# A change to a kernel

A Trainium2 kernel in raw Bass. Each change is traced through the code before it is run; then its result is given, and at the end why.

## The inputs

From the reference program:

~~~python
D_MODEL = 1024
BATCH = 1
SEQ = 256
DEPTH = 2
D_MIX = D_MODEL
N_MIXERS = 4
GROUP_W = D_MIX // N_MIXERS
MLA_HEADS = 4
MLA_V = GROUP_W // MLA_HEADS
MLA_NOPE = MLA_V
MLA_ROPE = MLA_NOPE // 2
MLA_Q_RANK = D_MODEL // 4
MLA_KV_RANK = D_MODEL // 8
ROPE_THETA = 10000.0
MAX_START = 4096
CONV_CH = GROUP_W
CONV_K = 3
GMLP_GROUPS = 4
GMLP_CHUNK = 128
NSA_HEADS = 4
NSA_DH = GROUP_W // NSA_HEADS
CMP_LEN = 32
CMP_STRIDE = 16
CMP_HIDDEN = 4 * NSA_DH
SEL_LEN = 64
N_SELECT = 16
WINDOW = 512
Q_BLOCK = 128
FORCE_SCORE = 1e4
D_FF = 7 * D_MODEL // 2
N_EXPERTS = 8
TOP_K = 2
EPS = 1e-6
NEG = -1e30
IN_SIZES = (MLA_Q_RANK, MLA_KV_RANK, MLA_ROPE,
            CONV_CH, CONV_CH, CONV_CH,
            GROUP_W, GROUP_W,
            NSA_HEADS * NSA_DH,
            NSA_DH, NSA_DH, NSA_DH, NSA_DH, NSA_DH, NSA_DH,
            NSA_HEADS * 3)
D_IN = sum(IN_SIZES)
kernel_name = 'hybrid_mla_conv_gmlp_nsa_moe'
~~~

The reference program's inputs, by name, type and shape:

~~~text
x: float32 [1, 256, 1024]
positions: int32 [1, 256]
attn_norm: float32 [2, 1024]
w_in: float32 [2, 1024, 2348]
mla_q_norm: float32 [2, 256]
mla_w_uq: float32 [2, 256, 384]
mla_kv_norm: float32 [2, 128]
mla_w_ukv: float32 [2, 128, 512]
conv_w: float32 [2, 3, 256]
gmlp_ln: float32 [2, 256]
gmlp_w_s: float32 [2, 4, 128, 128]
gmlp_b_s: float32 [2, 4, 128]
nsa_pe_k: float32 [2, 32, 64]
nsa_w1_k: float32 [2, 2048, 256]
nsa_w2_k: float32 [2, 256, 64]
nsa_pe_v: float32 [2, 32, 64]
nsa_w1_v: float32 [2, 2048, 256]
nsa_w2_v: float32 [2, 256, 64]
group_norm: float32 [2, 4, 256]
w_o: float32 [2, 1024, 1024]
ffn_norm: float32 [2, 1024]
dense_w_gate: float32 [1, 1024, 3584]
dense_w_up: float32 [1, 1024, 3584]
dense_w_down: float32 [1, 3584, 1024]
moe_router: float32 [1, 1024, 8]
moe_w_gate: float32 [1, 8, 1024, 3584]
moe_w_up: float32 [1, 8, 1024, 3584]
moe_w_down: float32 [1, 8, 3584, 1024]
final_norm: float32 [1024]
~~~

## The kernel

This version passes the check below. Parts that the changes do not touch are left out, as marked.

~~~python
from contextlib import ExitStack
import concourse.bass as bass
from concourse import mybir
ALU = mybir.AluOpType
ACT = mybir.ActivationFunctionType
F32 = mybir.dt.float32
F32R = mybir.dt.float32r
I32 = mybir.dt.int32
AX_X = mybir.AxisListType.X
P = 128
EPS = 1e-6
NEG = -1e30
TINY = 1.2e-38
NOPE, ROPE, HEADS = 64, 32, 4
QK = NOPE + ROPE
HALF = ROPE // 2
# ... lines 17 to 24 left out
W = 512
RING = 3
PARTS = 3
def hybrid_trunk(nc, x, positions, rope_inv, attn_norm, w_in, mla_q_norm, mla_w_uq, mla_kv_norm, mla_w_ukv,
# ... lines 29 to 31 left out
    _, SEQ, D = x.shape
    L = attn_norm.shape[0]
    NB = SEQ // P
    KT = D // P
# ... lines 36 to 38 left out
    E = moe_w_gate.shape[1]
    GW = D // 4
# ... lines 41 to 43 left out
    assert NB == 2 and L == 2 and KT == 8 and FF % W == 0 and E == 8
# ... lines 45 to 47 left out
    assert END == D_IN
    IN_CHUNKS = [(c, min(W, D_IN - c)) for c in range(0, D_IN, W)]
    NIN = len(IN_CHUNKS)
    MIX = NIN + 4
    assert MIX % RING == 0
# ... lines 53 to 57 left out
    AT = {piece: j for j, piece in enumerate(ORDER)}
    assert PIECES % (2 * RING) == 0 and PIECES % PARTS == 0
    chunk_mix = [0, MIX]
    WIDE = 2 * W
    MOE_CHUNKS = [(c, min(WIDE, FF - c)) for c in range(0, FF, WIDE)]
# ... lines 63 to 79 stand in the diff
    STEP_NARROW = [NARROW[a] for a, _ in STEPS]
    assert [a for a, c in STEPS if c == MC - 1] == list(range(E))
    MOE_ORDER = []
    for m in range(M + 1):
        if m < M:
# ... lines 85 to 88 left out
    assert len(MOE_ORDER) == E * PIECES
    MOE_AT = {piece: j for j, piece in enumerate(MOE_ORDER)}
    def last_piece(part, m):
        return MOE_AT[part, m, STEP_CHUNK[m][1] // (W // 2) - 1]
# ... lines 93 to 95 left out
    assert len(WIDE_J) == (E - NARROWS) * PIECES
# ... lines 97 to 99 left out
    def rounds_before(a, low=False):
        return sum((1 if NARROW[i] else 2) for i in range(a) if not (low and NARROW[i]))
    def rows_before(a):
        return sum((FEW if NARROW[i] else SLOTS) for i in range(a))
    def outs_before(a):
        return max([e + 1 for e in range(a) if NARROW[e] == NARROW[a]], default=0)
    def parks_before(a):
        return sum((2 if NARROW[i] else 1) for i in range(a))
    row_at, rows = {}, 0
    for name, n in (("attn", L * KT), ("ffn", L * KT), ("q", L * QR // P), ("kv", L * KVR // P),
                    ("group", L * KT), ("bs", L * 4), ("pe_k", L * 16), ("pe_v", L * 16)):
        row_at[name] = rows
        rows += n
    assert rows <= P
    with ExitStack() as ctx:
        def sb(name, shape, dt=F32):
            return ctx.enter_context(nc.sbuf_tensor(name, shape, dt))
        def sem(name):
            return ctx.enter_context(nc.semaphore(name))
        bank = [ctx.enter_context(nc.psum_tensor(f"bank{i}", [P, W], F32)) for i in range(8)]
        with nc.sbuf_tensor("ring_l", [P, RING, KT * W], F32R) as ring_l:
            pass
        ring = sb("ring", [P, RING, KT * W])
        with nc.sbuf_tensor("more", [P, KT * W // 2], F32) as more:
            pass
        with nc.sbuf_tensor("more_l", [P, KT * W // 2], F32R) as more_l:
            pass
        ln_row = sb("ln_row", [P, L, GW])
        cw_row = sb("cw_row", [P, L, 3 * GW])
        with nc.sbuf_tensor("most", [P, 2, KT * W // 2], F32) as most:
            pass
        with nc.sbuf_tensor("most_l", [P, 2, KT * W // 2], F32R) as most_l:
            pass
# ... lines 133 to 137 left out
        def tsb(name, shape):
            return temporary.enter_context(nc.sbuf_tensor(name, shape, F32))
# ... lines 140 to 142 left out
        with nc.sbuf_tensor("rt", [P, 4, NB, HEADS + 1, HALF], F32) as rt:
            pass
        conv_k = tsb("conv_k", [P, 3, NB, GW])
        with nc.sbuf_tensor("mask_r", [P, 3, P], F32R) as mask_r:
            pass
# ... lines 148 to 150 left out
        in_h = projecting.enter_context(nc.sbuf_tensor("in_h", [P, 2, KT * W // 2], F32R))
        in_l = projecting.enter_context(nc.sbuf_tensor("in_l", [P, 2, KT * W // 2], F32R))
        pxl = projecting.enter_context(nc.sbuf_tensor("pxl", [P, KT, SEQ], F32R))
# ... lines 154 to 164 left out
        behind = tsb("behind", [P, NB * (HEADS + 1) * QK + NB * HEADS * QK + NB * HEADS * DH + 4 * NB * (HEADS + 1) * HALF])
        junk = tsb("junk", [P, D])
        temporary.close()
        part_h = sb("part_h", [P, PARTS, KT * W // 2], F32R)
        with nc.sbuf_tensor("part_in", [P, PARTS, KT * W // 2], F32) as part_in:
            pass
        part_l = sb("part_l", [P, PARTS, KT * W // 2], F32R)
        xh = sb("xh", [P, KT, SEQ], F32R)
        xl = sb("xl", [P, KT, SEQ], F32R)
        hTh = sb("hTh", [P, NB, W], F32R)
        hTl = sb("hTl", [P, NB, W], F32R)
        sg = sb("sg", [P, NB, W])
        with nc.sbuf_tensor("fetch_3", [P, D], F32) as fetch_3:
            pass
        xn = sb("xn", [P, KT, FEW])
        hTn = sb("hTn", [P, W])
        pad = sb("pad", [P, 672])
        h = sb("h", [P, NB, D])
        with nc.sbuf_tensor("first", [P, 2, 2 * W], F32R) as first:
            pass
        xs = sb("xs", [P, NB, D])
        xs_flat = xs[:, :, :].rearrange("p b n -> p (b n)")
        nq5, nkk = NB * (HEADS + 1) * QK, NB * HEADS * QK
        q5 = xs_flat[:, 0:nq5].rearrange("p (b h d) -> p b h d", b=NB, h=HEADS + 1)
        kk = xs_flat[:, nq5:nq5 + nkk].rearrange("p (b h d) -> p b h d", b=NB, h=HEADS)
        with nc.sbuf_tensor("pxh", [P, KT, SEQ], F32R) as pxh:
            pass
        xT = sb("xT", [P, KT, SEQ])
        y = sb("y", [P, NB, D])
# ... lines 194 to 204 left out
        iota_s = sb("iota_s", [P, P])
# ... lines 206 to 215 left out
        fin_row = sb("fin_row", [P, D])
# ... lines 217 to 220 left out
        with nc.sbuf_tensor("fetch_2", [P, D], F32) as fetch_2:
            pass
# ... lines 223 to 249 left out
        okey = sb("okey", [P, 2, E])
# ... lines 251 to 257 left out
        place = sb("place", [P, E])
# ... lines 259 to 267 left out
        col = sb("col", [P, 3 * NB])
        gm = sb("gm", [P, NB, P])
        gg = sb("gg", [P, NB, P])
        ggT = sb("ggT", [P, NB, P])
        w_r4 = gm[:, :, :].rearrange("p b t -> p (b t)").rearrange("p (k n) -> p k n", k=KT)
        margin = gg[:, :, 0:E * E].rearrange("p b (e f) -> p b e f", f=E)
        beats = ggT[:, :, 0:E * E].rearrange("p b (e f) -> p b e f", f=E)
        lgT = ggT[:, :, :].rearrange("p b t -> p (b t)")
# ... lines 276 to 281 left out
        parked = nc.dram_tensor("parked", [rows_before(E - 1), D], F32).ap()
        fetched = [xT[:, 0:KT // 2, :].rearrange("p k t -> p (k t)"), xT[:, KT // 2:, :].rearrange("p k t -> p (k t)"),
                   fetch_2[:, :], fetch_3[:, :]]
        hid = y[:, 1, :].rearrange("p (s n) -> p s n", s=2)
        ye = y[:, 0, :]
# ... lines 287 to 395 left out
        s_gm = sem("slot_matrices_ready")
# ... lines 397 to 408 left out
        m_hT = sem("moe_hidden_turned")
        m_hTh = sem("moe_hidden_turned_high")
        m_hTl = sem("moe_hidden_turned_low")
        m_first = sem("first_slot_matrix_ready")
        m_gm = sem("moe_slot_matrices_ready")
# ... lines 414 to 418 left out
        m_ye = sem("moe_out_ready")
        m_ysp = sem("moe_scattered")
# ... lines 421 to 451 left out
        assert E * PIECES % (MOE_SLOTS * DENSE_ROUNDS) == 0
# ... lines 453 to 476 left out
        LAST = M - 1
        def halves(m):
            return STEP_CHUNK[m][1] // W
        def turn_at(m, half):
            if m == LAST:
                return MOE_AT[2, m - 1, 1]
# ... lines 483 to 497 stand in the diff
                assert STEP_OF[WIDE_AT[WIDE_AT.index(e) - 2], MC - 1] < m
            if e > 1 and NARROW[e]:
                assert STEP_OF[NARROW_AT[NARROW_AT.index(e) - 1], MC - 1] <= m
        WIDE_BEFORE = [max([i for i in range(m) if not STEP_NARROW[i]], default=0) for m in range(M)]
        assert not STEP_NARROW[GATES_STEP + 1]
# ... lines 503 to 506 left out
        OUT_AT = {last_piece(2, STEP_OF[e, MC - 1]): e for e in range(E)}
        EARLY = PARTS
        OUT_PARTS = ((0, 0, D), (1, 0, W), (1, W, W))
# ... lines 510 to 535 left out
        small(fin_row[:, :], final_norm.rearrange("(o n) -> o n", o=1).to_broadcast([P, D]))
        SMALL = 16 * len(small_loads)
        UNITS = [(kind, b, hs) for kind in range(3) for b, hs in ((0, (0, 1, 2, 3)), (1, (0, 1)), (1, (2, 3)))]
# ... lines 539 to 546 left out
        def _(sp):
# ... lines 548 to 564 left out
            def load_mixer(l):
# ... lines 566 to 583 left out
                for c in range(0, D, W):
                    load(q, tiled(q), w_o[l, :, c:c + W].rearrange("(k p) n -> p k n", p=P))
                    q += 1
            def load_ffn(f, l, wg, wu, wd, g=0):
                for j, (part, n, hh) in enumerate(ORDER):
# ... lines 589 to 594 left out
                    if part < 2:
                        src = (wg, wu)[part][hh * D // 2:(hh + 1) * D // 2, n * W:(n + 1) * W]
# ... lines 597 to 602 left out
            def load_experts():
                expert = [0] * E
                for j, (part, m, i) in enumerate(MOE_ORDER):
                    a, (c, n) = STEPS[m][0], STEP_CHUNK[m]
                    if a and (part, m, i) == (0, STEP_OF[a, 0], 0):
# ... lines 608 to 651 left out
        def _(pool):
# ... lines 653 to 658 left out
            for t, v in ((ident, 0.0), (amask, 0.0), (tri, 1.0), (ones, 1.0), (neghalf, -0.5), (hidR, 0.0),
                         (vcd, 0.0), (pc, 0.0), (shift, 0.0), (carry, 0.0), (cmask, 0.0), (cvalid, 1.0),
                         (cnt, 1.0)):
                ap = t[tuple(slice(None) for _ in t.shape)]
# ... lines 663 to 685 left out
            for r, a in enumerate(RANK_AT):
                pool.memset(rank_at[:, r:r + 1], float(a))
                pool.memset(row_at_rank[:, r:r + 1], float(rows_before(a)))
            pool.tensor_copy(iota_s[:, :], iota_i[:, :]).then_inc(s_const, 1)
# ... lines 690 to 711 left out
            for e in range(E - 1):
                pool.wait_ge(m_ye, e + 1)
                if NARROW[e]:
                    for side in range(2):
                        pool.dma_start(parked[rows_before(e):rows_before(e + 1), side * W:(side + 1) * W],
                                       ye[side * FEW:(side + 1) * FEW, 0:W]).then_inc(m_park, 16)
                else:
                    pool.dma_start(parked[rows_before(e):rows_before(e + 1), :], ye).then_inc(m_park, 16)
# ... lines 720 to 729 left out
        def _(pe):
            def mm(o, lhsT, rhs, start, stop):
                return nc.tensor.matmul(o, lhsT, rhs, start=start, stop=stop)
# ... lines 733 to 790 left out
            def project(l):
                for j, (c, n) in enumerate(IN_CHUNKS):
# ... lines 793 to 796 left out
                    for hh in range(2):
# ... lines 798 to 810 left out
                        for b in range(NB):
                            m = NB * j + b
                            if m >= 4 and hh == 0:
                                done = NIN * l + (m - 4) // 2 + 1
                                pe.wait_ge(s_pea if m % 2 == 0 else s_pev, done)
# ... lines 816 to 919 left out
            def scores(l, n):
                kind, b, hs = UNITS[n]
# ... lines 922 to 951 left out
            def values(l, n):
                kind, b, hs = UNITS[n]
                pe.wait_ge(s_tc, l * NU + n + 1)
                for j, hd in enumerate(hs):
                    o = bank[OUT_BANK[kind]][:, b * GW + hd * DH:b * GW + (hd + 1) * DH]
                    for kb in range(b + 1):
# ... lines 958 to 960 left out
                        i = mm(o, probT[:, n % 2, c:c + P], v, kb == 0, kb == b)
# ... lines 962 to 1009 left out
            def output_part(l, b, j, ks):
# ... lines 1011 to 1014 left out
                for k in ks:
# ... lines 1016 to 1018 left out
                    i = mm(bank[WO_BANK[b][j]][:, :], xT[:, k, b * P:(b + 1) * P], tile[:, k, :],
# ... lines 1020 to 1033 left out
            def ffn(f, blocks, c=0, g=0):
# ... lines 1035 to 1040 left out
                def piece(j):
# ... lines 1042 to 1044 left out
                    if part < 2:
# ... lines 1046 to 1051 left out
                        for b in range(blocks):
                            for k in range(4):
                                if blocks == 2 and j < 2 and b == 0 and k % 2 == 0:
                                    pe.wait_ge(s_xl, 2 * j + k // 2 + 1)
                                ks, xs_ = slice(k * W, (k + 1) * W), slice(b * P, (b + 1) * P)
# ... lines 1057 to 1059 left out
                    else:
                        if hh == 0:
                            pe.wait_ge(s_hTl, c * FS + (n + 1))
                        for b in range(blocks):
                            for k in range(2):
                                for side in range(2):
                                    ks = slice(k * D + side * W, k * D + (side + 1) * W)
                                    xs_ = slice((2 * hh + k) * P, (2 * hh + k + 1) * P)
                                    last = product3(bank[4 + 2 * b + side][:, :], hTh[:, b, xs_], hTl[:, b, xs_],
# ... lines 1069 to 1079 left out
            def gather(n):
                pe.wait_ge(s_gm, n + 1)
                for k in range(KT):
                    for b in range(NB):
                        last = mm(bank[6 + k // 4][:, (k % 4) * P:(k % 4 + 1) * P], xs[:, b, k * P:(k + 1) * P],
                                  gm[:, b, :], b == 0, b == NB - 1)
                last.then_inc(s_xep, 1)
            def turn_gates(n):
                for b in range(NB):
                    last = turn(bank[3][:, b * P:(b + 1) * P], gg[:, b, :])
# ... lines 1090 to 1104 left out
            def warm(count):
                for _ in range(count):
                    mm(bank[7][:, :], part_h[:, 0, 0:P], part_h[:, 0, 0:W], True, True)
# ... lines 1108 to 1110 left out
            for i in range(KT // 2):
                pe.wait_ge(s_xTv if i % 2 else s_xTa, t + 2 * (i // 2 + 1))
                for k in (2 * i, 2 * i + 1):
                    c = 32 * (k % 4)
                    last = mm(bank[0][c:c + 32, 0:SEQ], w_r4[:, k, :], xT[:, k, :],
# ... lines 1116 to 1121 left out
            for b in range(NB):
                last = mm(bank[1][:, b * E:(b + 1) * E], lgT[:, b * P:(b + 1) * P], fold[:, 0:E], True, True)
# ... lines 1124 to 1126 left out
            mm(bank[2][:, 0:2 * E], tri[:, :], rsg[:, 1].rearrange("p b e -> p (b e)"), True, False)
            mm(bank[2][:, E:2 * E], ones[:, :], rsg[:, 1, 0, :], False, True).then_inc(s_rk, 1)
            for b in range(NB):
                last = mm(bank[0][:, 0:E], ones[:, :], rsg[:, 1, b, :], b == 0, b == NB - 1)
            last.then_inc(s_rk, 1)
            warm(1)
            def scatter(m):
                pe.wait_ge(s_ye, m + 1)
                for b in range(NB):
                    for half in range(2):
                        last = mm(bank[6 - 2 * b + half][:, :], ggT[:, b, :], ye[:, half * W:(half + 1) * W],
                                  True, True)
                last.then_inc(s_ysp, 1)
            def gather_expert(e, r):
                if e == 0:
                    if r == 0:
                        pe.wait_ge(s_xs, 1)
                    for k in range(KT // 2):
                        for b in range(NB):
# ... lines 1146 to 1148 left out
                            last = mm(gather_bank(e, r)[:, k * P:(k + 1) * P], xs[:, b, kk_ * P:(kk_ + 1) * P],
# ... lines 1150 to 1152 left out
                if r == 0:
                    pe.wait_ge(m_gm, e)
                if e == 1:
                    pe.wait_ge(m_xl, rounds_before(1, low=True))
                if NARROW[e]:
                    for k in range(KT):
                        for b in range(NB):
                            last = mm(gather_bank(e, 0)[:, k * FEW:(k + 1) * FEW], xs[:, b, k * P:(k + 1) * P],
                                      gm[:, b, 0:FEW], b == 0, b == NB - 1)
                    last.then_inc(m_xep, 1)
                    return
                for k in range(KT // 2):
                    for b in range(NB):
                        kk_ = KT // 2 * r + k
                        last = mm(gather_bank(e, r)[:, k * P:(k + 1) * P], xs[:, b, kk_ * P:(kk_ + 1) * P],
                                  gm[:, b, :], b == 0, b == NB - 1)
                last.then_inc(m_xep, 1)
            def turn_gates_last():
                pe.wait_ge(m_gm, E - 1)
                for b in range(NB):
                    last = turn(bank[1][:, b * P:(b + 1) * P], gg[:, b, :])
# ... lines 1174 to 1184 stand in the diff
                if half == 0 and m and STEP_NARROW[m - 1]:
                    pe.wait_ge(m_hTh, turns_before(m))
                else:
                    past(pe, m_hTl, turns_before(m, low=True) + half)
# ... lines 1189 to 1191 left out
            def narrow_piece(j):
                part, m, i = MOE_ORDER[j]
                (e, chunk), n = STEPS[m], STEP_CHUNK[m][1]
                wide = n // 2
                w = MOE_IN[j % MOE_SLOTS]
                if part < 2:
# ... lines 1198 to 1205 left out
                    for k in range(ks):
                        for t in range(2):
                            kk_, at_ = i * ks + k, k * n + t * wide
                            last = mm(bank[2 * part][t * FEW:(t + 1) * FEW, 0:wide], xn[:, kk_, :],
                                      w[:, at_:at_ + wide], kk_ == 0, kk_ == KT - 1)
                else:
                    if i == 0:
                        pe.wait_ge(m_hTh, turns_before(m + 1))
                    if i == 0 and chunk == 0:
                        past(pe, m_ye, outs_before(e))
                    moe_landed(pe, j)
                    for k in range(2):
                        for side in range(2):
                            kk_, at_ = 2 * i + k, k * D + side * W
                            t, c = divmod(kk_, wide // P)
                            last = mm(bank[7][side * FEW:(side + 1) * FEW, :],
                                      hTn[:, c * P + t * FEW:c * P + (t + 1) * FEW], w[:, at_:at_ + W],
                                      chunk == 0 and kk_ == 0, chunk == MC - 1 and kk_ == n // P - 1)
                last.then_inc(s_used, 1)
            def moe_piece(j):
                part, m, i = MOE_ORDER[j]
                (e, chunk), n = STEPS[m], STEP_CHUNK[m][1]
                if NARROW[e]:
                    narrow_piece(j)
                    return
                side = WIDE_AT.index(e) % 2
                cs = slice(side * P, (side + 1) * P)
                pe.wait_ge(s_lo, PIECES + WIDE_N[j] + 1)
                wh, wl = part_h[:, WIDE_N[j] % PARTS, :], MOE_LOW[j % MOE_SLOTS]
                if part < 2:
                    ks = KT * W // 2 // n
                    if i == 0 and part == 0:
                        if chunk == 0 and m:
                            pe.wait_ge(m_xl, rounds_before(e + 1, low=True))
                        for g, at in GATHER_STEP.items():
                            if g > 1 and WIDE_BEFORE[m] < at < m:
                                if NARROW[g]:
# ... lines 1243 to 1245 left out
                        if m == GATES_STEP + 1:
# ... lines 1247 to 1252 left out
                    for half in range(n // W):
                        for k in range(ks):
                            kk_, at_ = i * ks + k, k * n + half * W
                            last = product3(bank[2 * part + half][:, :], xh[:, kk_, cs], xl[:, kk_, cs],
                                            wh[:, at_:at_ + W], wl[:, at_:at_ + W], kk_ == 0, kk_ == KT - 1)
                else:
                    if i % 2 == 0:
                        pe.wait_ge(m_hTl, turns_before(m, low=True) + i // 2 + 1)
                    if i == 0 and chunk == 0:
                        past(pe, m_ye, outs_before(e))
                    for side in range(2):
                        for k in range(2):
                            kk_, at_ = 2 * i + k, k * D + side * W
                            hs_ = slice((kk_ % 4) * P, (kk_ % 4 + 1) * P)
                            last = product3(bank[4 + side][:, :], hTh[:, kk_ // 4, hs_], hTl[:, kk_ // 4, hs_],
                                            wh[:, at_:at_ + W], wl[:, at_:at_ + W],
                                            chunk == 0 and kk_ == 0, chunk == MC - 1 and kk_ == n // P - 1)
# ... lines 1270 to 1272 left out
            for j in range(E * PIECES):
# ... lines 1274 to 1276 left out
                if j in GATHER_AT:
                    for r in range(1 if NARROW[GATHER_AT[j]] else 2):
# ... lines 1279 to 1295 left out
        def _(act):
# ... lines 1297 to 1299 left out
            def copy(dst, src, scale=1.0):
                return nc.scalar.activation(dst, src, ACT.Copy, scale=scale)
# ... lines 1302 to 1311 left out
            def mean_squares():
                for b in range(NB):
                    square(h[:, b, :], D ** -0.5, ms[:, b:b + 1])
# ... lines 1315 to 1363 left out
            for l in range(L):
# ... lines 1365 to 1450 left out
                for n, (kind, b, hs) in enumerate(UNITS):
# ... lines 1452 to 1456 left out
                    for j, hd in enumerate(hs):
                        i = nc.scalar.activation(
                            prob[:, n % 2, j * width:(j + 1) * width], bank[n % 2][:, j * width:(j + 1) * width],
                            ACT.Exp, bias=nmax[:, n % 2, j:j + 1],
                            accum_out=psums[:, kind, b * HEADS + hd:b * HEADS + hd + 1])
# ... lines 1462 to 1494 left out
                def block_squares(b):
                    act.wait_ge(s_hb, 4 * l + 2 * b + 2)
                    square(h[:, b, :], D ** -0.5, ms[:, b:b + 1])
# ... lines 1498 to 1534 left out
            def rows_from(m):
                act.wait_ge(s_used, m * PIECES + (E + 2) * PIECES)
                copy(ye[:, 0:W], bank[4][:, :])
                copy(ye[:, W:], bank[5][:, :]).then_inc(s_ye, 1)
# ... lines 1539 to 1544 left out
            def gates_out(n):
                act.wait_ge(s_ggp, n + 1)
                copy(ggT[:, :, :].rearrange("p b t -> p (b t)"), bank[3][:, 0:NB * P]).then_inc(s_ggT, 1)
            def rows_high(e, r):
                act.wait_ge(m_xep, rounds_before(e) + r + 1)
                if NARROW[e]:
                    for k in range(KT):
                        i = copy(xn[:, k, :], gather_bank(e, 0)[:, k * FEW:(k + 1) * FEW], columns("ffn", KT * (L - 1) + k))
                    i.then_inc(m_xe, 1)
                    return
                side = WIDE_AT.index(e) % 2
                for k in range(KT // 2):
                    kk_ = KT // 2 * r + k
                    i = copy(xh[:, kk_, side * P:(side + 1) * P], gather_bank(e, r)[:, k * P:(k + 1) * P],
                             columns("ffn", KT * (L - 1) + kk_))
                i.then_inc(m_xe, 1)
            def moe_silu(m):
                act.wait_ge(s_used, PIECES + last_piece(0, m) + 1)
                past(act, m_hid, m)
                if STEP_NARROW[m]:
                    wide = STEP_CHUNK[m][1] // 2
                    nc.scalar.activation(sg[:, 0, 0:wide], bank[0][:, 0:wide], ACT.Silu).then_inc(m_sg, 1)
                    return
                for half in range(halves(m)):
                    i = nc.scalar.activation(sg[:, half, :], bank[half][:, :], ACT.Silu)
                i.then_inc(m_sg, 1)
            def moe_turned(m, half):
                act.wait_ge(m_hT, turns_before(m) + half + 1)
                if STEP_NARROW[m]:
                    wide = STEP_CHUNK[m][1] // 2
                    copy(hTn[:, 0:wide], bank[6][:, 0:wide]).then_inc(m_hTh, 1)
                    return
                copy(hTh[:, half, :], bank[6][:, :]).then_inc(m_hTh, 1)
            def moe_out(e):
                act.wait_ge(s_used, PIECES + last_piece(2, STEP_OF[e, MC - 1]) + 1)
                past(act, m_park, 16 * parks_before(e))
# ... lines 1581 to 1589 stand in the diff
                copy(ggT[:, :, :].rearrange("p b t -> p (b t)"), bank[1][:, 0:NB * P]).then_inc(m_ggT, 1)
            rows_high(0, 0)
            rows_high(0, 1)
            act.wait_ge(s_lm, 1)
            nc.scalar.activation(gd[:, 1, :], gd[:, 0, :], ACT.Exp).then_inc(s_le, 1)
            for j in range(E * PIECES + 1):
# ... lines 1596 to 1600 left out
                if p in GATHER_AT:
                    for r in range(1 if NARROW[GATHER_AT[p]] else 2):
# ... lines 1603 to 1610 left out
            for b in range(NB):
                act.wait_ge(m_add, NB + b + 1)
                square(h[:, b, :], D ** -0.5, ms[:, b:b + 1])
# ... lines 1614 to 1617 left out
            with act.Fori(0, MAX_OVER) as i:
                with act.If(n_over > i):
# ... lines 1620 to 1624 left out
                    for b in range(NB):
                        act.wait_ge(s_achain, i * NB + (squared + b))
                        nc.scalar.activation(junk[:, 0:D], h[:, b, :], ACT.Square, scale=D ** -0.5,
# ... lines 1628 to 1631 left out
        def _(dve):
# ... lines 1633 to 1639 left out
            def ts(o, a, s1, s2, op0, op1=None):
                if op1 is None:
                    return nc.vector.tensor_scalar(o, a, s1, None, op0)
                return nc.vector.tensor_scalar(o, a, s1, s2, op0, op1)
# ... lines 1644 to 1646 left out
            link(ts(w8[:, :], iota_s[:, 0:E], -1.0, float(E), ALU.mult, ALU.add))
            link(nc.vector.memset(rsg[:, 2], 0.0))
            link(ts(rank_key[:, :], iota_s[:, 0:E], 0.0, float(1 << 16), ALU.is_equal, ALU.mult))
# ... lines 1650 to 1669 left out
            def scale_group(g):
                for b in range(NB):
                    c = 8 + NB * g + b
                    i = ts(xs[:, b, g * GW:(g + 1) * GW], y[:, b, g * GW:(g + 1) * GW], rs[:, c:c + 1], None,
                           ALU.mult)
                return i
            def group_out(l, g, b):
                dve.wait_ge(s_xp, XB * (3 * l + 1) + TURN_PLACE[g] + 1)
                for k in (2 * g, 2 * g + 1):
                    ts(xT[:, k, :], bank[b][:, (k % 2) * SEQ:(k % 2 + 1) * SEQ], columns("group", KT * l + k), None,
# ... lines 1680 to 1685 left out
            for l in range(L):
# ... lines 1687 to 1700 left out
                for j, (c, n) in enumerate(IN_CHUNKS):
# ... lines 1702 to 1706 left out
                    ts(proj[:, 1, c:c + n], bank[4 + (NB * j + 1) % 4][:, 0:n], rs[:, 1:2], None,
# ... lines 1708 to 1710 left out
                    if j == 1:
                        dve.wait_ge(s_crs, l + 1)
                        for b in range(NB):
                            ts(cn[:, b, 0:QR], proj[:, b, CQ:CQ + QR], rs[:, 2 + b:3 + b], None, ALU.mult)
                            i = ts(cn[:, b, QR:], proj[:, b, CKV:CKV + KVR], rs[:, 4 + b:5 + b], None, ALU.mult)
                        i.then_inc(s_cn, 1)
                    if j == NIN - 3:
# ... lines 1718 to 1731 left out
                        if l == 0:
                            link(nc.vector.tensor_copy(pos_f[:, :], pos_i[:, :]))
                            for b in range(NB):
                                link(ts(ang[:, b, :], inv[:, :], pos_f[:, b:b + 1], None, ALU.mult))
                            link(ts(turns[:, :, :], ang[:, :, :], 0.15915494309189535, ROUND_MAGIC, ALU.mult, ALU.add))
                            link(ts(turns[:, :, :], turns[:, :, :], -ROUND_MAGIC, None, ALU.add))
                            for part in (TWO_PI_HI, TWO_PI_LO):
                                link(ts(sin_t[:, :, :], turns[:, :, :], part, None, ALU.mult))
                                link(tt(ang[:, :, :], ang[:, :, :], sin_t[:, :, :], ALU.subtract))
                            link(ts(turns[:, :, :], ang[:, :, :], PI_SAFE, -PI_SAFE, ALU.min, ALU.max))
                            link(ts(ang[:, :, :], ang[:, :, :], 1.5707963267948966, None, ALU.add))
                            link(ts(cos_t[:, :, :], ang[:, :, :], PI_SAFE, -6.283185307179586, ALU.is_gt, ALU.mult))
                            link(tt(ang[:, :, :], ang[:, :, :], cos_t[:, :, :], ALU.add))
                            ts(ang[:, :, :], ang[:, :, :], PI_SAFE, -PI_SAFE, ALU.min, ALU.max).then_inc(s_ang, 1)
                    if j == NIN - 2:
# ... lines 1747 to 1752 left out
                        for b in range(NB):
                            link(ts(gel[:, b, GW:], gel[:, b, GW:], mv[:, b, 0:1], rs[:, 6 + b:7 + b],
# ... lines 1755 to 1796 left out
                def row_max(n):
                    kind, b, hs = UNITS[n]
# ... lines 1799 to 1806 left out
                for n in range(NU):
                    row_max(n)
                    if n == 3:
# ... lines 1810 to 1812 left out
                        link(ts(hid_z, hid_z, GELU_CUBE, 1.0, ALU.mult, ALU.add))
                        tt(hid_z, hid_z, hid_x, ALU.mult).then_inc(s_hg, 1)
                    if n == 4:
# ... lines 1816 to 1825 left out
                        link(ts(hid_e, hid_e, 1.0, None, ALU.add))
# ... lines 1827 to 1832 left out
                    if n == 5:
# ... lines 1834 to 1844 left out
                        link(ts(gexp[:, :, :], gexp[:, :, :], 1.0, None, ALU.add))
# ... lines 1846 to 1947 left out
            wide = [P, NB, E]
            nc.vector.tensor_copy(lgT, bank[0][:, 0:SEQ]).then_inc(s_lt, 1)
            link(tt(rank_hot[:, :, :], iota_s[:, None, 0:E].to_broadcast([P, E, E]),
                    iota_s[:, 0:E, None].to_broadcast([P, E, E]), ALU.is_ge))
            link(ts(rank_hot[:, :, :], rank_hot[:, :, :], TINY, None, ALU.mult))
# ... lines 1953 to 1962 left out
            ts(rsg[:, 1], above[:, :, :], 2.0, None, ALU.is_lt).then_inc(s_sel, 1)
            def gates():
                for k in range(2):
                    i = ts(oh[:, k], above[:, :, :], float(k), None, ALU.is_equal)
# ... lines 1967 to 1973 left out
            def gates_shared():
                dve.wait_ge(s_le, 1)
                link(ts(gd[:, 2, :], gd[:, 1, :], 1.0, None, ALU.add))
                link(nc.vector.reciprocal(gw[:, 0, :], gd[:, 2, :]))
                link(tt(gw[:, 1, :], gd[:, 1, :], gw[:, 0, :], ALU.mult))
                for k in range(2):
                    link(tt(oh[:, k], oh[:, k], gw[:, k, :, None].to_broadcast(wide), ALU.mult))
                link(tt(rsg[:, 2], oh[:, 0], oh[:, 1], ALU.add))
            def first_slots():
                dve.wait_ge(s_rk, 1)
                link(nc.vector.tensor_copy(rsg[:, 0].rearrange("p b e -> p (b e)"), bank[2][:, 0:NB * E]))
# ... lines 1985 to 1991 stand in the diff
                tt(pick[:, :, :], rsg[:, :, :, :].rearrange("p k b e -> p (k b) e"),
                   eqm[:, None, :].to_broadcast([P, 3 * NB, E]), ALU.mult).then_inc(s_col, 1)
                ts(cnt[:, 0:1], cnt[:, 0:1], 1.0, None, ALU.add).then_inc(s_col, 1)
                dve.wait_ge(s_col, COLS * n + 3)
                nc.vector.tensor_reduce(col[:, :], pick[:, :, :], AX_X, ALU.add).then_inc(s_col, 1)
                dve.wait_ge(s_col, COLS * n + 4)
# ... lines 1998 to 2006 stand in the diff
                dve.wait_ge(s_xe, n + 1)
                for k in range(KT):
                    i = nc.vector.scalar_tensor_tensor(
                        out=xl[:, k, 0:P], in0=bank[6 + k // 4][:, (k % 4) * P:(k % 4 + 1) * P],
# ... lines 2011 to 2023 left out
            def moe_rows_low(e, r):
                dve.wait_ge(m_xe, rounds_before(e) + r + 1)
                side = WIDE_AT.index(e) % 2
                for k in range(KT // 2):
                    kk_, cs = KT // 2 * r + k, slice(side * P, (side + 1) * P)
# ... lines 2029 to 2033 left out
            def moe_product(m):
# ... lines 2035 to 2037 left out
                if STEP_NARROW[m]:
                    wide = STEP_CHUNK[m][1] // 2
                    tt(hid[:, 0, 0:wide], bank[2][:, 0:wide], sg[:, 0, 0:wide], ALU.mult).then_inc(m_hid, 1)
# ... lines 2041 to 2044 left out
            def moe_turned(m, half):
                dve.wait_ge(m_hTh, turns_before(m) + half + 1)
                tt(hTl[:, half, :], bank[6][:, :], hTh[:, half, :].bitcast(F32), ALU.subtract).then_inc(m_hTl, 1)
            def token_rows():
                ts(stays[:, :], place[:, :], float(E - 1), None, ALU.is_lt)
                link(tt(keep[:, :, :], rsg[:, 0], cap[:, None, :].to_broadcast(wide), ALU.is_lt))
                link(tt(keep[:, :, :], keep[:, :, :], stays[:, None, :].to_broadcast(wide), ALU.mult))
# ... lines 2052 to 2054 left out
                link(tt(kval[:, :, :], row_base[:, None, :].to_broadcast(wide), rsg[:, 0], ALU.add))
                for k in range(2):
                    tt(ksel[:, k], oh[:, k], keep[:, :, :], ALU.mult)
                link(ts(rt_a[:, :, :], oh[:, 0], 0.0, None, ALU.is_gt))
                for k in range(2):
                    if k:
                        link(ts(rt_a[:, :, :], oh[:, 1], 0.0, None, ALU.is_gt))
# ... lines 2062 to 2072 left out
            def add_last(r):
                dve.wait_ge(m_ysp, r + 1)
# ... lines 2075 to 2077 left out
            def expert_order():
# ... lines 2079 to 2086 left out
                link(tt(rank_hot[:, :, :], rank[:, :, None].to_broadcast(square),
                        iota_s[:, None, 0:E].to_broadcast(square), ALU.is_equal))
                link(tt(rank_cmp[:, :, :], rank_hot[:, :, :], rank_at[:, None, :].to_broadcast(square), ALU.mult))
                link(nc.vector.tensor_reduce(place[:, :], rank_cmp[:, :, :], AX_X, ALU.add))
                link(tt(rank_cmp[:, :, :], place[:, None, :].to_broadcast(square),
                        iota_s[:, 0:E, None].to_broadcast(square), ALU.is_equal))
                link(tt(rank_cmp[:, :, :], rank_cmp[:, :, :], iota_s[:, None, 0:E].to_broadcast(square), ALU.mult))
# ... lines 2094 to 2102 left out
            def crowded():
                link(ts(cap[:, :], rank[:, :], float(E - NARROWS), float(FEW - SLOTS), ALU.is_ge, ALU.mult))
                link(ts(cap[:, :], cap[:, :], float(SLOTS), None, ALU.add))
                link(tt(okey[:, 0, :], total[:, :], cap[:, :], ALU.is_gt))
                link(nc.vector.tensor_tensor_scan(okey[:, 1, :], ones[:, 0:E], okey[:, 0, :], 0.0,
                                                  ALU.mult, ALU.add))
                link(nc.vector.tensor_reduce(over_f[:, 0:1], okey[:, 1, :], AX_X, ALU.max))
                link(tt(okey[:, 0, :], okey[:, 0, :], okey[:, 1, :], ALU.mult))
                link(tt(over_e[:, :, :], okey[:, 0:1, :].to_broadcast([P, MAX_OVER, E]),
                        iota_s[:, 1:MAX_OVER + 1, None].to_broadcast([P, MAX_OVER, E]), ALU.is_equal))
                link(tt(over_e[:, :, :], over_e[:, :, :], iota_s[:, None, 0:E].to_broadcast([P, MAX_OVER, E]), ALU.mult))
                link(nc.vector.tensor_reduce(over_f[:, 1:], over_e[:, :, :], AX_X, ALU.add))
                nc.vector.tensor_copy(over_i[:, :], over_f[:, :]).then_inc(s_over, 1)
            for j in range(E * PIECES + 1):
# ... lines 2117 to 2121 left out
                if p in GATHER_AT and not NARROW[GATHER_AT[p]]:
                    for r in range(2):
                        moe_rows_low(GATHER_AT[p], r)
                if p == GATE_SHARES_AT:
                    gates_shared()
                    crowded()
                if p == ROWS_KNOWN_AT:
                    token_rows()
# ... lines 2130 to 2136 stand in the diff
                    split_moe(j)
            for n in range(1, 2 * NB):
                add_fetched(n)
            dve.wait_ge(s_col, COLS * (E - 1))
            dve.wait_ge(m_ggp, 1)
            link(tt(rsg[:, 0], rsg[:, 0], cap[:, None, :].to_broadcast(wide), ALU.subtract))
# ... lines 2143 to 2145 left out
            dve.wait_ge(m_comb, 2 * NB)
            for r in range(4):
                add_last(r)
            dve.wait_ge(m_add, 4)
# ... lines 2150 to 2156 stand in the diff
            dve.wait_ge(s_ms, L + 1)
            dve.sem_inc(s_h, 1)
            dve.wait_ge(s_rs, L + 1)
            for b, c, n in OUT_PARTS:
# ... lines 2161 to 2166 left out
def kernel(**inputs):
# ... lines 2168 to 2174 left out
    for name in _INS:
        a = _np.ascontiguousarray(rope_inv if name == 'rope_inv' else inputs[name])
        arrays[f"in_{name}_dram"] = a
        args.append(nc.dram_tensor(f"in_{name}_dram", a.shape, _mybir.dt.from_np(a.dtype), kind="ExternalInput").ap())
    shape = tuple(inputs['x'].shape)
    args.append(nc.dram_tensor("out_0_dram", shape, F32, kind="ExternalOutput").ap())
# ... lines 2181 to 2183 left out
~~~

## The check

Each version is built for the chip and then run in the instruction-level simulator with its race detector on. The run must end, and the outputs must be finite and agree with the reference within bounds. A version can fail by a data race, a semaphore race, a deadlock, NaN or inf, wrong values, a read of memory that it has not written, or a refusal by the build. The simulator fills memory that was never written with NaN and refuses most reads of bytes that still belong to an earlier tile.

## Change 1, to the kernel above

~~~diff
--- before.py
+++ after.py
@@ -63,17 +63,17 @@
     MC = len(MOE_CHUNKS)
     M = E * MC
     SLOTS, FEW = P, P // 2
-    NARROW = (False, True, True, False, True, False, True, False)
+    NARROW = (False, True, False, True, False, True, False, True)
     NARROWS = sum(NARROW)
     WIDE_AT = [a for a in range(E) if not NARROW[a]]
     NARROW_AT = [a for a in range(E) if NARROW[a]]
     RANK_AT = WIDE_AT + NARROW_AT
     MAX_OVER = 2 * SEQ // (SLOTS + 1)
-    assert len(NARROW) == E and not NARROW[0] and not NARROW[E - 1] and RANK_AT[0] == 0
+    assert len(NARROW) == E and not NARROW[0] and NARROW[E - 1] and RANK_AT[0] == 0
     wide_steps = [(a, c) for a in WIDE_AT for c in range(MC)]
     narrow_steps = [(a, c) for a in NARROW_AT for c in range(MC)]
     STEPS = [(narrow_steps if kind == "N" else wide_steps).pop(0)
-             for kind in "WNWNWNWN" "NWNWNWNW" "NWNNWNWN" "WNWNWNWW"]
+             for kind in "WWNWNWNW" "NWNWNWNW" "NWNWNWNW" "NWNWNWNN"]
     assert len(STEPS) == M and STEPS[0] == (0, 0) and STEPS[M - 1] == (E - 1, MC - 1)
     STEP_OF = {step: m for m, step in enumerate(STEPS)}
     STEP_CHUNK = [MOE_CHUNKS[c] for _, c in STEPS]
@@ -483,15 +483,15 @@
             return MOE_AT[0, m + 1, (0, min(2, 2 * halves(m + 1) - 1))[half]]
         TURN_AT = {turn_at(m, half): (m, half) for m in range(M)
                    for half in range(1 if STEP_NARROW[m] else halves(m))}
-        GATHER_STEP = {1: 0, 2: 7, 3: 8, 4: 14, 5: 16, 6: 21, 7: 25}
+        GATHER_STEP = {1: 1, 2: 4, 3: 8, 4: 12, 5: 16, 6: 20, 7: 24}
         GATHER_AT = {(last_piece(1, m) if e > 1 and NARROW[e] else MOE_AT[0, m, 3] if e > 1 else MOE_AT[1, m, 1]): e
                      for e, m in GATHER_STEP.items()}
-        SLOTS_AT = {MOE_AT[0, 0, 1]: 1, MOE_AT[0, 3, 1]: 2, MOE_AT[0, 8, 0]: 3, MOE_AT[0, 10, 1]: 4,
-                    MOE_AT[0, 16, 0]: 5, MOE_AT[0, 18, 1]: 6, MOE_AT[0, 23, 1]: 7}
-        GATES_STEP = STEP_OF[NARROW_AT[-1], MC - 1]
+        SLOTS_AT = {MOE_AT[0, 1, 1]: 1, MOE_AT[0, 2, 3]: 2, MOE_AT[0, 6, 1]: 3, MOE_AT[0, 10, 1]: 4,
+                    MOE_AT[0, 14, 1]: 5, MOE_AT[0, 18, 1]: 6, MOE_AT[0, 22, 1]: 7}
+        GATES_STEP = STEP_OF[E - 1, 0]
         GATES_AT = MOE_AT[1, GATES_STEP, 0]
-        GATE_SHARES_AT = MOE_AT[0, 5, 1]
-        ROWS_KNOWN_AT = MOE_AT[0, 5, 3]
+        GATE_SHARES_AT = MOE_AT[0, 10, 3]
+        ROWS_KNOWN_AT = MOE_AT[0, 14, 3]
         for e, m in GATHER_STEP.items():
             assert m < STEP_OF[e, 0] and (e == 1 or STEP_NARROW[m])
             if not NARROW[e] and WIDE_AT.index(e) > 1:
@@ -1174,11 +1174,11 @@
                 last.then_inc(m_ggp, 1)
             def scatter_last(r):
                 half, b = divmod(r, 2)
-                if b == 0:
-                    pe.wait_ge(m_ye, E + half)
+                rows = slice(half * FEW, (half + 1) * FEW)
                 if r == 0:
+                    pe.wait_ge(m_ye, E)
                     pe.wait_ge(m_ggT, 1)
-                mm(bank[(6, 7, 4, 5)[r]][:, :], ggT[:, b, :], ye[:, half * W:(half + 1) * W], True, True).then_inc(m_ysp, 1)
+                mm(bank[(6, 7, 4, 5)[r]][:, :], ggT[rows, b, :], ye[rows, 0:W], True, True).then_inc(m_ysp, 1)
             def turn_moe(m, half):
                 if half == 0:
                     pe.wait_ge(m_hid, m + 1)
@@ -1581,9 +1581,7 @@
                 if NARROW[e]:
                     copy(ye[:, 0:W], bank[7][:, :]).then_inc(m_ye, 1)
                     return
-                i = copy(ye[:, 0:W], bank[4][:, :])
-                if e == E - 1:
-                    i.then_inc(m_ye, 1)
+                copy(ye[:, 0:W], bank[4][:, :])
                 copy(ye[:, W:], bank[5][:, :]).then_inc(m_ye, 1)
             def moe_gates():
                 act.wait_ge(m_ggp, 1)
@@ -1985,7 +1983,7 @@
                 for b in range(NB):
                     ts(gm[:, b, :], iota_s[:, :], rsg[:, 0, b, 0:1], rsg[:, 1, b, 0:1],
                        ALU.is_equal, ALU.mult).then_inc(m_first, 1)
-            def slots(n, key, done, shares):
+            def slots(n, key, done, sides):
                 n = n - 1
                 ts(eqm[:, :], key, cnt[:, 0:1], None, ALU.is_equal).then_inc(s_col, 1)
                 dve.wait_ge(s_col, COLS * n + 1)
@@ -1998,9 +1996,10 @@
                 for b in range(NB):
                     i = ts(gm[:, b, :], iota_s[:, :], col[:, b:b + 1], col[:, NB + b:NB + b + 1],
                            ALU.is_equal, ALU.mult)
-                    if shares:
-                        i = ts(gg[:, b, :], iota_s[:, :], col[:, b:b + 1], col[:, 2 * NB + b:2 * NB + b + 1],
-                               ALU.is_equal, ALU.mult)
+                    for side in range(sides):
+                        wide_ = P // sides
+                        i = ts(gg[:, b, side * wide_:(side + 1) * wide_], iota_s[:, 0:wide_], col[:, b:b + 1],
+                               col[:, 2 * NB + b:2 * NB + b + 1], ALU.is_equal, ALU.mult)
                 i.then_inc(done, 1)
             COLS = 4
             def rows_low(n):
@@ -2130,7 +2129,7 @@
                 if p in SLOTS_AT:
                     e = SLOTS_AT[p]
                     dve.wait_ge(m_xep, rounds_before(e))
-                    slots(e, place[:, :], m_gm, e == E - 1)
+                    slots(e, place[:, :], m_gm, 2 if e == E - 1 else 0)
                 if j == E * PIECES - 1:
                     add_fetched(0)
                 if j in WIDE_N and EARLY <= j:
@@ -2150,7 +2149,7 @@
             dve.sem_inc(s_ysa, 1)
             with dve.Fori(0, MAX_OVER) as i:
                 with dve.If(n_over > i):
-                    slots(i + E, okey[:, 0, :], s_gm, True)
+                    slots(i + E, okey[:, 0, :], s_gm, 1)
                     rows_low(i)
                     ffn(i + (E + 1), 1, i + 1, i + (E + 1 - NARROWS))
                     add(i)
~~~

### Trace

**Step 1. Hunks in order.**
- `NARROW`, its assert, and the kinds string: roles of experts 2 to 7 and the order of the 32 steps; the last expert becomes narrow.
- `GATHER_STEP`, `SLOTS_AT`, `GATES_STEP`, `GATE_SHARES_AT`, `ROWS_KNOWN_AT`: positions of gathers, slot matrices, the gate turn into bank 1, and gate arithmetic.
- `scatter_last`: operands become `ggT[rows, b, :]` and `ye[rows, 0:W]`, 64 partitions each; banks 6, 7, 4, 5; one wait `m_ye >= E`.
- `moe_out`: the extra `m_ye` increment for the last wide expert is removed.
- `slots`: `shares` becomes `sides`; `gg` is written in one or two column blocks.
- Two calls: `2 if e == E - 1 else 0`, and `1` in the overflow loop.

**Step 2. Step table.** FF is 3584, so the chunks have widths 1024, 1024, 1024, 512 and MC = 4, M = 32. `WIDE_AT` = [0, 2, 4, 6] and `NARROW_AT` = [1, 3, 5, 7]. The new string holds 16 W and 16 N.
- Wide: e0 at 0, 1, 3, 5; e2 at 7, 9, 11, 13; e4 at 15, 17, 19, 21; e6 at 23, 25, 27, 29.
- Narrow: e1 at 2, 4, 6, 8; e3 at 10, 12, 14, 16; e5 at 18, 20, 22, 24; e7 at 26, 28, 30, 31.

Last chunks fall at 5, 8, 13, 16, 21, 24, 29, 31, so experts end in order 0 to 7 and `STEPS[31] == (7, 3)`. Those asserts hold.

**Step 3. Gather asserts.** Steps 1, 4, 8, 12, 16, 20, 24 lie before the first steps 2, 7, 10, 15, 18, 23, 26, and all but the first are narrow. For wide e4, expert 0 ends at 5 < 12; for e6, expert 2 ends at 13 < 20. For narrow e3, e5, e7 the previous narrow expert ends at 8, 16, 24, equal to the gather step. `GATES_STEP` = 26 and step 27 is wide. The printed asserts close.

**Step 4. Slot positions.** Do the DVE waits find gathers already issued? Slots 2 wait for `rounds_before(2)` = 3, and expert 1 gathers in step 1. Slots 3 wait for 5, and expert 2 gathers at (0, 4, 3). Slots 7 wait for 11, and expert 6 gathers at (0, 20, 3), before (0, 22, 1). No printed wait points forward. `gather_bank` is left out, so its bank for expert 1 at the new step cannot be judged.

**Step 5. Gate turn.** Does `turn_gates_last` write bank 1 while ACT still reads it for step 25? Its position is (1, 26, 0). The turns of step 25 sit at pieces 0 and 2 of part 0 of step 26, and `pe.wait_ge(m_hid, m + 1)` demands product 25, which uses `sg` from silu 25. Bank 1 has been read by then. Narrow steps use banks 0 and 2 only. The guard at `if m == GATES_STEP + 1:` is reached in wide step 27; its body is left out.

**Step 6. Last scatter.** Narrow outputs stand in `ye` as 64 rows for columns 0:512 and 64 rows for 512:1024. `gg` receives `iota_s[:, 0:64]` in each block, so after the turn `ggT[64 + s, b, token]` matches `ye[64 + s, 0:W]`. Rows start at 0 and 64, legal row groups, and both operands share their start. The Trainium skill, under PSUM, warns that writes from different row tiles into one bank and quadrant collide; here the four outputs go to banks 6, 7, 4, 5, all different. Bank 7 is written after `m_ye >= 8`, which follows expert 7's copy out of it. With the removed increment the eight experts give exactly 8, so the count agrees.

**Step 7. The last turn.** `turn_at` is unchanged: `if m == LAST: return MOE_AT[2, m - 1, 1]`. For m = 31 the turn is placed at piece 1 of part 2 of step 30. What does that part still read afterwards?

In the old order, steps 30 and 31 were both wide. Step 31 has width 512, one half, so its turn filled `hTh[:, 0, :]` and `hTl[:, 0, :]`. Step 30 reads `hTh[:, kk_ // 4, hs_]`: pieces 0 and 1 (kk_ 0 to 3) read half 0, and pieces 2 and 3 read half 1. Once piece 1 had been issued, half 0 was no longer needed. Piece 1 suits that layout.

In the new order both steps are narrow and share one `hTn`, `[P, W]`. Step 30 has n = 1024, wide = 512, four pieces. The read is `hTn[:, c * P + t * FEW:c * P + (t + 1) * FEW]` with `t, c = divmod(kk_, 4)`:
- piece 0: kk_ 0, 1, columns 0:64 and 128:192;
- piece 1: kk_ 2, 3, columns 256:320 and 384:448;
- piece 2: kk_ 4, 5, t = 1, columns 64:128 and 192:256;
- piece 3: kk_ 6, 7, columns 320:384 and 448:512.

ACT's `moe_turned(31, 0)` has wide = 256 and runs `copy(hTn[:, 0:wide], bank[6][:, 0:wide])`. It overwrites columns 0:256, including all that piece 2 has yet to read.

**Step 8. Is that copy ordered after piece 2?** Its only wait is `act.wait_ge(m_hT, turns_before(m) + half + 1)`, met by the turn itself. PE issues that turn at piece 1, whether just before or just after it; piece 2 is issued later in either case. `turn_moe` waits for `m_hid` 32 and, since step 30 is narrow, for `m_hTh >= turns_before(31)`, which frees bank 6 from the previous copy but says nothing of `hTn`. On the PE side, `narrow_piece` waits on `m_hTh` only at `i == 0`; piece 2 only waits for its weights and then issues. So ACT's write and PE's read of the same SBUF bytes have no edge. The Trainium skill, in the overview, says the engines run in parallel and synchronise only through semaphores.

Could omitted lines close it? The body of the `MOE_ORDER` loop and the three lines ending `turn_moe` are left out, but `last_piece` takes the highest index as last, so piece 2 follows piece 1. The ACT function is printed whole.

**Step 9. Did earlier adjacent narrow steps show this?** The old string had steps 18 and 19 both narrow, but there the turn of 19 was at `MOE_AT[0, 20, 0]`. In the loop over m, part 2 of step 18 belongs to the round of m = 19, ahead of that point, so all reads of `hTn` were issued on the same in-order matmul stream before the turn. The LAST branch is the only placement inside the previous step's part 2.

**Step 10. Weighing.** The narrow layout of step 6, its counts and banks look consistent. The failing place is the last turn: ACT's write of `hTn[:, 0:256]` against PE's piece 2 of step 30, unordered on every schedule. Should ACT win, expert 7's output would be wrong too, but the detector reports the missing order first. Nothing printed makes the build refuse or any wait hang. The forecast is a data race on `hTn`.

Verdict before the run: it fails with a data race (chance of passing: 5 in 100).

### Result

The version failed with a data race.

~~~text
RaceCondition: Single-core race (core 0)
WRITE(hTn) without proper synchronization with prior op READ(hTn) which is PE instruction #5228, but this WRITE is only synchronized with PE instructions through #5226.
Prior Instruction I-8358 :  PE Matmult out=[dt.float32@bank7_set+32768:[[512, 64], [1, 512]]] in=[dt.float32@ring_set+4608:[[12288, 128], [1, 512]], dt.float32@hTn_set+64:[[512, 128], [1, 64]]] start_tensor_calc=False stop_tensor_calc=False tile_size=(128, 64) tile_position=(0, 64) 
Current Instruction I-10592 : ACT Activation wait:S[moe_hidden_turned]>=44 out=[dt.float32@hTn_set:[[512, 128], [1, 256]]] in=[dt.float32@bank6_set:[[512, 128], [1, 256]], 0, 1, 0] func=ActivationFunctionType.Copy  update:S[moe_hidden_turned_high]++1
~~~

## Trying a fix

Step 7 found it: ACT's 256-column write of `hTn` is turn 31's copy; PE #5228 reads columns 64:128 for piece 2 of step 30, past the synchronised #5226. The repair must place the last turn after that part's final piece, where matmul order covers every read.

~~~diff
--- before.py
+++ after.py
@@ -480,5 +480,5 @@
         def turn_at(m, half):
             if m == LAST:
-                return MOE_AT[2, m - 1, 1]
+                return last_piece(2, m - 1)
             return MOE_AT[0, m + 1, (0, min(2, 2 * halves(m + 1) - 1))[half]]
         TURN_AT = {turn_at(m, half): (m, half) for m in range(M)
~~~

For `m = 31` the turn moves to piece 3 of step 30, so its `m_hT` increment follows all reads of `hTn`. Part 2 of step 31 still waits for `m_hTh` before its first read, and no turn is added or dropped, so counts stay. The risks are the left-out loop lines, likely keyed alike on all engines, and a second fault hidden behind the race, such as in the gathers or the 64-row scatter. Passing is the likelier outcome. Chance of passing: 72 in 100.

The patched version failed with a data race.

~~~text
RaceCondition: Single-core race (core 0)
WRITE(fetch_3) without proper synchronization with prior op READ(xn) which is PE instruction #5202, but this WRITE is only synchronized with PE instructions through #5180. The current op is SDMA packets on SWDGE queue 0 (qPoolDynamic) engines 0,1,2,3,4,5,6,7,8,9,10,11,12,13,14,15 (#13 on engine 0).
Prior Instruction I-8325 :  PE Matmult out=[dt.float32@bank2_set+32768:[[512, 64], [1, 256]]] in=[dt.float32@most_set+2304:[[4096, 128], [1, 256]], dt.float32@xn_set:[[512, 128], [1, 64]]] start_tensor_calc=True stop_tensor_calc=False tile_size=(128, 64) tile_position=(0, 64) 
[cut]
~~~

### A second try, on top of the first

The `hTn` race is gone; another one that it hid now shows. `fetch_3` is released before `xn` and `hTn` are allocated, and its D columns cover both. The write is Pool's DMA into it, synchronised with PE to #5180; #5202 reads `xn` for expert 7. By its bank 2, width 256 and start flag it opens part 1 of step 31. Counting back 16 matmuls of part 0 and likely four of turn 30 puts #5180 at the end of step 29's part 2: expert 6, whose row is parked last. The new `NARROW` and kinds string make expert 6 wide and keep expert 7 on `xn` and `hTn` to the end. The fetch needs D columns free after expert 6. `hTh` has exactly 1024, and its last wide read lies within #5180.

~~~diff
--- before.py
+++ after.py
@@ -172,9 +172,9 @@
         xh = sb("xh", [P, KT, SEQ], F32R)
         xl = sb("xl", [P, KT, SEQ], F32R)
+        with nc.sbuf_tensor("fetch_3", [P, D], F32) as fetch_3:
+            pass
         hTh = sb("hTh", [P, NB, W], F32R)
         hTl = sb("hTl", [P, NB, W], F32R)
         sg = sb("sg", [P, NB, W])
-        with nc.sbuf_tensor("fetch_3", [P, D], F32) as fetch_3:
-            pass
         xn = sb("xn", [P, KT, FEW])
         hTn = sb("hTn", [P, W])
~~~

`fetch_3` now covers only `hTh`, which no narrow step touches, and the fetch already waits past its last wide use. The space total stays, because the block is released at once. The overflow loop writes `hTh` again, but DVE waits for `m_add` 4 before its slot matrices start that work. Left-out Pool waits, the place of `fetch_2` and the wrong-value check on the 64-row scatter remain unproven, so passing is likely but not sure. Chance of passing: 73 in 100.

The patched version passed the check.

The check's pass confirms both placements together; the patched version was not run on a chip. The patch cures both faults: the copy follows every step 30 read of the columns that it writes, and the fetch lands in `hTh`. The loop line that places a turn before or after its piece is left out, but piece 3 reads only columns from 256 up, which the copy does not write, so the order holds either way. "The repair must place the last turn after that part's final piece" is too strong: separate `hTn` columns would also do. The second try says that #5202 opens part 1. Its output starts at partition 64, so `t` is 1 and it is the second matmul of that part; the count back to #5180 must take in #5201 too. "likely four of turn 30" guessed at left-out lines.

## Why change 1 failed

The rule for a buffer reused across engines: a write needs a wait that covers the last read of the old contents, and of PE's matmuls the turn's increment covers only those issued before it. Before change 1 the halves of `hTh` and `hTl` protected these lines.

The second rule concerns an overlay: a fetch may be laid over buffers only if its waits cover their last users before it. Before change 1 the last narrow expert was 6, ending at step 29. Its output had to be ready before its rows were parked, so a fetch behind that park came after the last reads of `xn` and `hTn`. Expert 7 was wide and used neither. Now expert 7 is narrow and has no park for the fetch to follow.

A chip could be harmed too: the Trainium skill's overview says that engines run in parallel and order only through semaphores. Piece 2 could take step 31's values, and expert 7 could multiply fetched rows in place of its own.

The trace in hindsight. The forecast of a data race on `hTn` was right, by the right cause; steps 7 and 8 decided it and hold. One sentence of step 5 is too broad: narrow steps use banks 0 and 2 only for their gate and up products; their turn goes to bank 6 and their down projection to bank 7, so bank 1 stays free of these four uses, as the step concludes. The first result settles the doubt in step 8 about omitted lines: none ordered the copy after piece 2. `gather_bank` in step 4 and the guard body in step 5 were not tested alone, but the patched version passes with both unchanged. Step 9's placement of part 2 in the round loop rested on left-out lines; it also names only steps 18 and 19, though 7 and 8 were adjacent narrow steps as well. The trace never asked about `fetch_3`, laid over `xn` and `hTn`, and the first try's run showed that this overlay was a second fault.

To carry over. When a reordering changes which kind of step comes last, recheck each special case written for the last step against the buffer layout of the new kind: which reads remain after the early write's semaphore is met. Check overlays on buffers that now stay live to the end as well.
